# A change to a kernel

A Trainium2 kernel in raw Bass. Each change is traced through the code before it is run; then its result is given, and at the end why.

## The inputs

From the reference program:

~~~python
D_MODEL = 1024
BATCH = 1
SEQ = 1024
DEPTH = 2
DEC_BATCH = 8
DEC_SEQ = 1
PAST_LEN = 2048
PAGE_SIZE = 128
HEAD_DIM = 64
MIX_WIDTH = D_MODEL
N_HEADS = MIX_WIDTH // HEAD_DIM
H_A = N_HEADS // 2
H_B = N_HEADS - H_A
W_A = H_A * HEAD_DIM
W_B = H_B * HEAD_DIM
DILATED_PATTERNS = ((128, 1), (512, 4), (2048, 16))
WIN_MAX = max(w for w, _ in DILATED_PATTERNS)
BAND_BLOCK = 128
ROPE_THETA = 500000.0
ROT_DIM = HEAD_DIM // 4
MLSTM_CHUNK = 128
D_FF = 11 * D_MODEL // 4
CONV_W = 3
PLE_DIM = 256
RMS_EPS = 1e-6
NEG_INF = -1e30
IN_SPLITS = (W_A, 2 * W_A, 3 * W_A, 3 * W_A + W_B, 3 * W_A + 2 * W_B, 3 * W_A + 3 * W_B, 3 * W_A + 4 * W_B)
IN_COLS = 3 * W_A + 4 * W_B + 2 * H_B
kernel_name = 'dilated_mlstm_hybrid_step'
_drawn_inputs = setup_inputs
def setup_inputs(seed: int = 0) -> dict:
    key = jax.random.key(seed)
    ks = jax.random.split(key, 28)
    f32 = jnp.float32
    nrm = lambda k, shape, scale: jax.random.normal(k, shape, f32) * scale
    gain = lambda k, shape: 1.0 + 0.05 * jax.random.normal(k, shape, f32)
    w_buf = min(WIN_MAX, PAST_LEN)
    b_gates = jnp.concatenate([nrm(ks[10], (DEPTH, H_B), 0.1),
                               3.0 + 2.0 * jax.random.uniform(ks[11], (DEPTH, H_B), f32)], axis=-1)
    return {
        'x_prompt': nrm(ks[0], (BATCH, SEQ, D_MODEL), 1.0),
        'x_sample': nrm(ks[1], (DEC_BATCH, DEC_SEQ, D_MODEL), 1.0),
        'cache_win_k': nrm(ks[2], (DEPTH, DEC_BATCH, w_buf, H_A, HEAD_DIM), 1.0),
        'cache_win_v': nrm(ks[3], (DEPTH, DEC_BATCH, w_buf, H_A, HEAD_DIM), 1.0),
        'state_C': nrm(ks[4], (DEPTH, DEC_BATCH, H_B, HEAD_DIM, HEAD_DIM), 0.1),
        'state_n': nrm(ks[5], (DEPTH, DEC_BATCH, H_B, HEAD_DIM), 0.5),
        'state_m': nrm(ks[6], (DEPTH, DEC_BATCH, H_B), 0.5),
        'state_conv': nrm(ks[7], (DEPTH, DEC_BATCH, CONV_W - 1, D_FF), 1.0),
        'p_prompt': nrm(ks[8], (DEPTH, BATCH, SEQ, PLE_DIM), 1.0),
        'p_sample': nrm(ks[9], (DEPTH, DEC_BATCH, DEC_SEQ, PLE_DIM), 1.0),
        'norm_mix': gain(ks[12], (DEPTH, D_MODEL)),
        'w_in': nrm(ks[13], (DEPTH, D_MODEL, IN_COLS), D_MODEL ** -0.5),
        'q_norm': gain(ks[14], (DEPTH, HEAD_DIM)),
        'k_norm': gain(ks[15], (DEPTH, HEAD_DIM)),
        'b_gates': b_gates,
        'out_norm_a': gain(ks[16], (DEPTH, W_A)),
        'out_norm_b': gain(ks[17], (DEPTH, W_B)),
        'w_out': nrm(ks[18], (DEPTH, MIX_WIDTH, D_MODEL), MIX_WIDTH ** -0.5),
        'norm_ffn': gain(ks[19], (DEPTH, D_MODEL)),
        'w_up': nrm(ks[20], (DEPTH, D_MODEL, 2 * D_FF), D_MODEL ** -0.5),
        'conv_w': nrm(ks[21], (DEPTH, CONV_W, D_FF), CONV_W ** -0.5),
        'conv_b': nrm(ks[22], (DEPTH, D_FF), 0.02),
        'w_down': nrm(ks[23], (DEPTH, D_FF, D_MODEL), D_FF ** -0.5),
        'norm_ple': gain(ks[24], (DEPTH, D_MODEL)),
        'w_ple_gate': nrm(ks[25], (DEPTH, D_MODEL, D_MODEL), D_MODEL ** -0.5),
        'w_ple_proj': nrm(ks[26], (DEPTH, PLE_DIM, D_MODEL), PLE_DIM ** -0.5),
    }
def setup_inputs(seed=0):
    import zlib
    import numpy as np
    out = dict(_drawn_inputs(seed))
    spreads = {}
    factors = {'conv_b': 3.434, 'norm_ple': 4.709}
    for name, (base, spread) in spreads.items():
        noise = np.random.default_rng([zlib.crc32(name.encode()), seed]).standard_normal(out[name].shape)
        drawn = base * np.exp(spread * noise) if base else spread * noise
        out[name] = __import__('jax').numpy.asarray(drawn.astype(out[name].dtype))
    for name, factor in factors.items():
        out[name] = (out[name] * factor).astype(out[name].dtype)
    return out
~~~

## The kernel

This version passes the check below. Parts that the changes do not touch are left out, as marked.

~~~python
from contextlib import ExitStack
import math
import numpy as np
import concourse.bass as bass
from concourse import mybir
F32 = mybir.dt.float32
F32R = mybir.dt.float32r
I32 = mybir.dt.int32
ALU = mybir.AluOpType
ACT = mybir.ActivationFunctionType
AX = mybir.AxisListType
P = 128
D = 1024
KT = D // P
SEQ = 1024
DEPTH = 2
NB = 8
TOK = SEQ + NB
NT = SEQ // P
CH = TOK // 3
PAST = 2048
HD = 64
NH = 8
WA = NH * HD
PAIRS = NH // 2
# ... lines 26 to 29 left out
CW = 3
PLE = 256
# ... lines 32 to 34 left out
WBLK = 2048
NSLOT = 4
PIECES = 4
ZW = 4 * P + 2
VO = 2 * P
OG = VO + 2 * (HD + 1)
DIL = ((128, 1), (512, 4), (2048, 16))
NVEC = 2 * NB + CW + 1
GCOL = 3 * P
def rows(t):
    return P if t < NT else NB
# ... lines 46 to 55 left out
GEMM_IN = 0
GEMM_OUT = GEMM_IN + 2 * PAIRS * (NT + 1)
GEMM_FFN = GEMM_OUT + 24
GEMM_PLE = GEMM_FFN + 36 * FG
GEMM_ALL = GEMM_PLE + 48
# ... lines 61 to 76 left out
BLOCKS = block_list()
NBLK = len(BLOCKS)
B_IN, B_OUT, B_FFN = 0, 4 * PAIRS, 4 * PAIRS + 4
B_PLE = B_FFN + 3 * FG
def raw_value(g):
    return 16 * sum(BLOCKS[m % NBLK][2] for m in range(g % NSLOT, g + 1, NSLOT))
# ... lines 83 to 128 left out
    return 2 if t % 2 or t == NT else 0
# ... lines 130 to 141 stand in the diff
    sc_exp_in=1, sc_exp=1, sa_done=1, sa_stored=16, mem_done=1, mh_stored=32, cst_in=16, cst_out=48,
    ys_in=48, yt_ready=9, yn_done=9, yh_done=18, yl_done=18, yst_in0=32, yst_in1=32, yst_in2=32, yst_in3=32, wo_done=24,
# ... lines 144 to 149 left out
def since(l):
    def at(sem, v):
        return sem, l * PER[sem.name] + v
    return at
# ... lines 154 to 156 left out
    def __call__(self, ins, sem=None, wait=True):
        sem = self.step if sem is None else sem
# ... lines 159 to 163 left out
def build(nc, A, O):
    with ExitStack() as ctx:
        def sb(name, shape, dt=F32, stack=ctx):
            return stack.enter_context(nc.sbuf_tensor(name, shape, dt))
        def sem(name):
            return ctx.enter_context(nc.semaphore(name))
        def shared(name, shape, before, stack=ctx):
# ... lines 171 to 174 left out
        lo, lof = shared("lo", [P, KT, TOK], "vectors")
        whi = sb("whi", [P, NSLOT, WBLK], F32R)
        wlo, raw = shared("wlo", [P, NSLOT, WBLK], "raw")
        raw = raw[:, :].rearrange("p (s n) -> p s n", s=NSLOT)
# ... lines 179 to 189 left out
        ssq = sb("ssq", [P, 2 * (NT + 1)])
        yrs = sb("yrs", [P, 2 * (NT + 1)])
        yt2 = sb("yt2", [P, 2 * (NT + 1)])
        rope = sb("rope", [P, NT + 1, 4 * RH])
        one1 = sb("one1", [P, 1])
        eps = sb("eps", [P, 1])
        mid = ctx.enter_context(ExitStack())
        zt = sb("zt", [P, 2, NT + 1, ZW], F32, mid)
        rowr = sb("rowr", [P, SEQ], F32, mid)
        att = sb("att", [P, 4096], F32, mid)
        kvb = sb("kvb", [P, 4, WA], F32, mid)
        yb = sb("yb", [P, NT, P], F32, mid)
        kT = sb("kT", [P, SEQ], F32, mid)
# ... lines 203 to 208 left out
        den = sb("den", [P, 2], F32, mid)
        mx = sb("mx", [P, 2], F32, mid)
        dsum = sb("dsum", [P, 3, 2], F32, mid)
        oa = sb("oa", [P, P], F32, mid)
# ... lines 213 to 218 stand in the diff
        sv = sb("sv", [HD, 2, HD], F32, mid)
        heads = sb("heads", [HD, NH], F32, mid)
        mz = sb("mz", [P, 3 * HD], F32, mid)
        mn = sb("mn", [P, HD], F32, mid)
        mt = sb("mt", [P, HD], F32, mid)
        mh = sb("mh", [P, 2, HD // 2], F32, mid)
        mg = sb("mg", [P, 16], F32, mid)
# ... lines 226 to 230 left out
        X = sb("X", [P, KT, TOK], F32, late)
# ... lines 232 to 252 left out
        fin_turned, fin_evac_a, fin_evac_v = sem("fin_turned"), sem("fin_evac_a"), sem("fin_evac_v")
# ... lines 254 to 260 stand in the diff
            "ss_ready", "rstd_done", "rcol_ready", "rcol_done")]
        gz_abs, gz_ln, lf_done, gates_read = [sem(n) for n in ("gz_abs", "gz_ln", "lf_done", "gates_read")]
        z_done, qk_norm, qk_ssq, qk_rs, turned, q_evac, k_evac = [sem(n) for n in (
# ... lines 264 to 278 stand in the diff
        kq_used, st_ready, sp_max, sp_exp, pj_ready, pj_back, pj_done = [sem(n) for n in (
# ... lines 280 to 283 left out
        v_used, so_done, sc_exp_in, sc_exp = [sem(n) for n in ("v_used", "so_done", "sc_exp_in", "sc_exp")]
        sa_done, sa_stored, mem_done, mh_stored = sem("sa_done"), sem("sa_stored"), sem("mem_done"), sem("mh_stored")
        cst_in, cst_out = sem("cst_in"), sem("cst_out")
        ys_in, yt_ready, yn_done, yh_done, yl_done = [sem(n) for n in (
            "ys_in", "yt_ready", "yn_done", "yh_done", "yl_done")]
        yst_in = [sem(f"yst_in{s}") for s in range(4)]
# ... lines 290 to 297 left out
        def weight_sources(g):
# ... lines 299 to 303 left out
            if kind == "in":
                p, half = j // 2, j % 2
                first, cnt = (0, 3) if p < PAIRS else (3, 4)
# ... lines 307 to 333 left out
        def cs_rows(l, r, n):
            return lof[r:r + n, l * DFF:(l + 1) * DFF]
        def gst_rows(a, n=KT):
            return lof[a:a + n, DEPTH * DFF:DEPTH * DFF + P]
        Cs, Ct = [lof[:, j * 2048:(j + 1) * 2048].rearrange("p (v k) -> p v k", k=HD) for j in (0, 1)]
        sm = lof[0:HD, 7168:7168 + 385]
        pZ = lof[:, 5632:5632 + 3 * WA]
        sown = lof[0:HD, 4096:4096 + WA].rearrange("p (h d) -> p h d", h=NH)
        zb = lof[0:HD, 7760:7760 + 3 * HD].rearrange("p (s d) -> p s d", s=3)
        small = lof[0:HD, 7960:7960 + 16]
        sall = att[:, 3840:3840 + 3 * HD].rearrange("p (r b h) -> p r b h", r=3, b=NB)
        def value_place(i):
            s = i % 19
            if s >= 16:
                return lof[:, 4096 + (s - 16) * WA:4096 + (s - 15) * WA]
            return hif[:, s * WA:(s + 1) * WA]
        def y_stage(t):
            if t < 2:
                return kvb[:, 2 * t:2 * t + 2, :].rearrange("p a c -> p (a c)")
            a = (3 if t == NT else (t - 2) % 4) * D
            return att[:, a:a + D]
# ... lines 355 to 360 left out
        def _(sp):
# ... lines 362 to 398 left out
            for l in range(DEPTH):
                at = since(l)
                B = l * NBLK
                sp.dma_start(O["conv_s"][l][:, 0, :], A["state_conv"][l][:, 1, :]).then_inc(cs_copied, 16)
                sp.wait_ge(*at(x_spilled, 64))
                sp.wait_ge(*at(split_lo, 24))
                sp.wait_ge(*at(sq_used, 24))
# ... lines 406 to 411 stand in the diff
                    if p < PAIRS:
                        sp.wait_ge(*at(qk_norm, 3 * (p + 1)))
                    sp.wait_ge(*at(z_done, (NT + 1) * (p + 1)))
                    for c in range(2):
                        sp.dma_start(Zd[first + c, :, cols], zt[0:NB, z, NT, c * P:(c + 1) * P]).then_inc(z_stored[z], 16)
                    vv = zt[0:NB, z, NT, VO:OG].rearrange("p (e d) -> p e d", e=2)[:, :, 0:HD]
                    sp.dma_start(Zd[first + 2, :, cols].rearrange("b (e d) -> b e d", e=2), vv).then_inc(z_stored[z], 16)
# ... lines 419 to 444 left out
                def cached(name, b, r):
                    win, dil = DIL[r]
                    src = A[name][l, b].rearrange("w h d -> w (h d)")
# ... lines 448 to 472 left out
                for p in range(PAIRS, 2 * PAIRS - 1):
                    h2 = p % PAIRS
                    if p == PAIRS:
# ... lines 476 to 480 left out
                        for g in range(1, 4):
                            sp.dma_start(rowr[32 * g:32 * g + NH, :], rowr[0:NH, :]).then_inc(r_in, 16)
                        sp.dma_start(Gd[0], gz[0:NB, NT, 0:NH]).then_inc(mg_stored, 16)
                        sp.dma_start(Gd[1], gz[0:NB, NT, NH:2 * NH]).then_inc(mg_stored, 16)
                        m_row = att[0:NH, 3 * SEQ + SEQ - 1:4 * SEQ]
                        sp.dma_start(O["m_p"][l].rearrange("z h -> h z"), m_row).then_inc(mg_stored, 16)
                    for i in range(max(2, NT * h2), NT * (h2 + 1)):
# ... lines 488 to 496 stand in the diff
                last = 2 * PAIRS - 1
                sp.wait_ge(*at(gemm_done, GEMM_OUT))
                sp.dma_start(lof[:, 0:2048], A["state_C"][l].rearrange("b h (x v) k -> (b h x) (v k)", x=2)).then_inc(cst_in, 16)
                sp.wait_ge(*at(z_stored[0], stored_value(last - 1)))
                sp.wait_ge(*at(z_stored[1], stored_value(last - 2) + 48))
                for j in range(3):
                    sp.dma_start(zb[:, j, :], Zd[j].rearrange("b (h d) -> (b h) d", d=HD)).then_inc(zb_in, 16)
                for x in range(2):
                    for j in range(2):
                        sp.dma_start(mz[x:P:2, j * HD:(j + 1) * HD], Zd[3 + j].rearrange("b (h d) -> (b h) d", d=HD)).then_inc(mz_in, 16)
                        sp.dma_start(mg[x:P:2, j:j + 1], Gd[j].rearrange("b h -> (b h)").rearrange("(q a) -> q a", a=1)).then_inc(mz_in, 16)
                    sp.dma_start(mg[x:P:2, 2:3], A["state_m"][l].rearrange("b h -> (b h)").rearrange("(q a) -> q a", a=1)).then_inc(mz_in, 16)
                    sp.dma_start(mn[x:P:2, :], A["state_n"][l].rearrange("b h k -> (b h) k")).then_inc(mz_in, 16)
                sp.dma_start(mz[:, 2 * HD:2 * HD + 32], Zd[5].rearrange("b (r d) -> (b r) d", d=32)).then_inc(mz_in, 16)
                for i in range(19):
# ... lines 512 to 525 stand in the diff
                for i in range(19, 24):
                    sp.wait_ge(*at(v_used, i - 18))
                    load_values(i)
                sp.wait_ge(*at(mem_done, 1))
                sp.dma_start(O["C_s"][l].rearrange("b h (x v) k -> (b h x) (v k)", x=2), lof[:, 0:2048]).then_inc(cst_out, 16)
                sp.dma_start(O["n_s"][l].rearrange("b h k -> (b h) k"), mn[0:P:2, :]).then_inc(cst_out, 16)
                sp.dma_start(O["m_s"][l].rearrange("b h -> (b h)").rearrange("(q a) -> q a", a=1), mg[0:P:2, 3:4]).then_inc(cst_out, 16)
                sp.dma_start(Hd.rearrange("b (r d) -> (b r) d", d=32), mh[:, 0, :]).then_inc(mh_stored, 16)
                sp.dma_start(Sd[1].rearrange("b (r d) -> (b r) d", d=32), mh[:, 1, :]).then_inc(mh_stored, 16)
# ... lines 535 to 541 stand in the diff
                    sp.wait_ge(*at(yt_ready, t - 3))
                    load_y(t)
                sp.wait_ge(*at(mh_stored, 32))
                sp.wait_ge(*at(yt_ready, 6))
                sp.dma_start(y_stage(NT)[0:NB, WA:D], Sd[1]).then_inc(ys_in, 16)
# ... lines 547 to 599 left out
        def _(pool):
            def split(g):
                s, used = g % NSLOT, BLOCKS[g % NBLK][3]
                pool.wait_ge(w_hi, g + 1)
                n = used // PIECES
                for x in range(PIECES):
                    r = slice(x * n, (x + 1) * n)
                    pool.tensor_tensor(out=wlo[:, s, r], in0=raw[:, s, r], in1=whi[:, s, r].bitcast(F32),
                                       op=ALU.subtract).then_inc(w_split, 1)
            pool.memset(ones[:, :], 1.0).then_inc(const_set, 1)
            pool.memset(eps[:, :], EPS).then_inc(const_set, 1)
            pool.memset(one1[:, :], 1.0).then_inc(const_set, 1)
# ... lines 612 to 619 stand in the diff
                nc.tensor.matmul(out, a_lo, b_hi, start=first, stop=False)
                nc.tensor.matmul(out, a_hi, b_lo, start=False, stop=False)
                return nc.tensor.matmul(out, a_hi, b_hi, start=False, stop=last)
            def split_done(g):
                pe.wait_ge(w_split, PIECES * (g + 1))
# ... lines 625 to 659 left out
            for l in range(DEPTH):
                at = since(l)
                B = l * NBLK
# ... lines 663 to 817 left out
                for q in range(PAIRS):
# ... lines 819 to 823 left out
                    def kq(c):
                        if c:
                            pe.wait_ge(*at(sc_done, NT * q + c))
                        for e in range(2):
                            r = slice(HD * e, HD * e + HD)
                            mm = nc.tensor.matmul(ps[:, e, 0:P], kT[r, c * P:(c + 1) * P],
# ... lines 830 to 843 stand in the diff
                            nc.tensor.matmul(ps[0:HD, 6, :], pZ[:, a:a + HD], value_place(i), start=(i == 0), stop=(i == 23)).then_inc(v_used, 1)
# ... lines 845 to 910 left out
                pe.wait_ge(*at(n_read, NT * PAIRS))
                pe.wait_ge(*at(ct_done, PAIRS))
# ... lines 913 to 918 stand in the diff
                        pe.wait_ge(*at(yl_done, 2 * n))
# ... lines 920 to 923 left out
                def turn_embedding(t):
# ... lines 925 to 930 left out
                    src = ylf[:, t * PLE:(t + 1) * PLE] if t < NT else yhf[0:NB, 0:PLE]
# ... lines 932 to 1041 left out
            for t in range(NT + 1):
# ... lines 1043 to 1046 left out
                for k in range(KT):
                    mm = nc.tensor.transpose(ps[0:m, 2 * (t % 2) + k // 4, (k % 4) * P:(k % 4 + 1) * P], X[:, k, tok(t)], ident[:, :])
                mm.then_inc(fin_turned, 1)
# ... lines 1050 to 1058 stand in the diff
                sem, value = at(sq_used, 24 * i + n - 1)
                if value > 0:
                    act.wait_ge(sem, value)
                do(nc.scalar.activation(sq[:, n % 2, :], X[:, k, col(c)], ACT.Square), sq_ready, wait=False)
            def high(l, i, c, k):
                n = (3 * l + i) * KT + k
                do(nc.scalar.activation(hi[:, k, col(c)], X[:, k, col(c)], ACT.Identity, scale=gains[:, n:n + 1]), split_hi, wait=False)
# ... lines 1066 to 1080 left out
            for l in range(DEPTH):
                at = since(l)
                B = l * NBLK
                def z_evac(p, t):
                    m = rows(t)
                    z = p % 2
                    if t == 0 and p >= 2:
                        act.wait_ge(*at(z_stored[z], stored_value(p - 2)))
                        if p - 2 < PAIRS:
# ... lines 1090 to 1096 stand in the diff
                    src = ps[0:m, z_bank(p, t), :]
                    r = rcol[0:m, t:t + 1]
                    do(nc.scalar.activation(zt[0:m, z, t, 0:2 * P], src[:, 0:2 * P], ACT.Identity, scale=r), wait=False)
                    if p >= PAIRS:
                        do(nc.scalar.activation(zt[0:m, z, t, OG:ZW], src[:, 3 * P:4 * P], ACT.Identity, scale=r), wait=False)
# ... lines 1102 to 1106 left out
                def evac_third(p, x):
                    act.wait_ge(*at(turned, 2 * (3 * p + x) + 1))
                    q3 = qkA[p % 2][0][:, third(x), :]
                    src = ps[:, 6, 0:q3.shape[1] * P].rearrange("p (t n) -> p t n", n=P)
# ... lines 1111 to 1115 left out
                def probabilities(p, u):
# ... lines 1117 to 1120 left out
                    do(nc.scalar.activation(s, s, ACT.Exp, scale=SCALE, bias=nm[:, g % 2:g % 2 + 1],
                                             accum_out=dsum[:, g // 2 % 3, g % 2:g % 2 + 1]), p_done, wait=False)
# ... lines 1123 to 1150 left out
                for p in range(PAIRS):
                    for u in range(NU):
# ... lines 1153 to 1167 left out
                        if u in (3, 5):
                            round_block(B + 2 * (p + 2) + u // 5)
                        if p == 0 and u == 9:
# ... lines 1171 to 1181 stand in the diff
                        if q + 1 < PAIRS:
                            for t in tiles(first, last):
                                z_evac(p + 1, t)
                    if q == 0:
                        act.wait_ge(*at(gc_ready, 1))
# ... lines 1187 to 1193 stand in the diff
                    if q:
                        act.wait_ge(*at(n_ready, NT * q))
                    for c in range(NT):
                        do(nc.scalar.activation(att[:, 2 * SEQ + c * P:2 * SEQ + (c + 1) * P], ps[:, 3 + c // 4, (c % 4) * P:(c % 4 + 1) * P],
                                                ACT.Exp, bias=mpb[:, q, c:c + 1]), iw_done if c == NT - 1 else None, wait=False)
                    next_tiles(10, 14)
                    act.wait_ge(*at(rm_done, 2 * (q + 1)))
                    for c in range(NT):
                        for e in range(2):
                            d = att[:, e * SEQ + c * P:e * SEQ + (c + 1) * P]
# ... lines 1204 to 1223 stand in the diff
                        do(nc.scalar.activation(hi[:, 4 * j:4 * j + 4, tok(t)], z, ACT.Copy), yh_done)
                def embedding_high(t):
                    m = rows(t)
# ... lines 1227 to 1313 left out
        def _(dve):
            v = nc.vector
            do = Steps(dve, dve_step)
            def rsqrt(y, t, s, count, done):
                e, r = count * EPS, float(count) ** 0.5
                bits = y.bitcast(I32)
                do(v.tensor_scalar(y, s, e, None, ALU.add))
                do(v.tensor_scalar(bits, bits, 1, None, ALU.logical_shift_right))
                do(v.tensor_scalar(bits, bits, -1, 0x5F375A00, ALU.mult, ALU.add))
                for n in range(3):
                    do(v.scalar_tensor_tensor(out=t, in0=y, scalar=-0.5, in1=y, op0=ALU.mult, op1=ALU.mult))
                    do(v.scalar_tensor_tensor(out=t, in0=s, scalar=e, in1=t, op0=ALU.add, op1=ALU.mult))
                    if n < 2:
                        do(v.scalar_tensor_tensor(out=y, in0=t, scalar=1.5, in1=y, op0=ALU.add, op1=ALU.mult))
                do(v.tensor_scalar(t, t, r, 1.5 * r, ALU.mult, ALU.add))
                do(v.tensor_tensor(out=y, in0=y, in1=t, op=ALU.mult), done)
# ... lines 1330 to 1360 left out
            for l in range(DEPTH):
# ... lines 1362 to 1395 left out
                for c in range(3):
                    row_rstd(at, 0, c)
                    dve.wait_ge(*at(rcol_ready, c + 1))
                    own = [t for t in range(NT + 1) if chunk_of(t) == c]
# ... lines 1400 to 1425 left out
                def evac_third(p, x):
                    dve.wait_ge(*at(turned, 2 * (3 * p + x) + 2))
                    k3 = qkA[p % 2][1][:, third(x), :]
                    src = ps[:, 6, 0:k3.shape[1] * P].rearrange("p (t n) -> p t n", n=P)
                    do(v.tensor_copy(k3, src), k_evac, wait=False)
                def evac_k(p):
                    for half in range(2):
                        dve.wait_ge(*at(turned, 2 * turned_value(p, half)))
# ... lines 1434 to 1443 stand in the diff
                        do(v.tensor_tensor(out=ssum, in0=ssum, in1=yt2[:, own], op=ALU.add))
                def masked(p, u):
# ... lines 1446 to 1454 left out
                    src = ps[:, 2 * e:2 * e + 2, :].rearrange("p b n -> p (b n)")[:, 0:n]
# ... lines 1456 to 1510 left out
                def sample_max():
                    dve.wait_ge(*at(zb_in, 48))
                    do(v.tensor_tensor(out=sv[:, 0, :], in0=zb[:, 0, :], in1=zb[:, 1, :], op=ALU.mult))
                    do(v.tensor_reduce(out=small[:, 4:5], in_=sv[:, 0, :], axis=AX.X, op=ALU.add))
                    do(v.tensor_scalar(sm[:, 384:385], small[:, 4:5], float(np.log(3.0) / SCALE), None, ALU.add))
                    dve.wait_ge(*at(st_ready, 1))
                    do(v.tensor_copy(sm[:, 0:384], ps[0:HD, 6, 0:384]))
                    do(v.tensor_reduce(out=small[:, 4:5], in_=sm, axis=AX.X, op=ALU.max))
                    do(v.tensor_scalar(small[:, 10:11], small[:, 4:5], -SCALE, None, ALU.mult), sp_max)
                def sample_weights():
                    dve.wait_ge(*at(sp_exp, 1))
# ... lines 1522 to 1530 stand in the diff
                        do(v.tensor_copy(own, src), pj_done if r == 2 else None, wait=False)
                ig_, lf_, m0_, m1_ = (mg[:, j:j + 1] for j in range(4))
                iw_, ws_, em_ = (mg[:, j:j + 1] for j in (7, 8, 9))
# ... lines 1534 to 1568 left out
                for q in range(PAIRS):
                    p = PAIRS + q
                    if q == 0:
# ... lines 1572 to 1583 left out
                        do(v.tensor_tensor(out=rowr[0:NH, :], in0=bb, in1=mm_, op=ALU.subtract), rows_done)
                        dve.wait_ge(*at(gc_ready, 1))
# ... lines 1586 to 1602 stand in the diff
                        dve.wait_ge(*at(n_ready, NT * q))
# ... lines 1604 to 1607 left out
                    for e in range(2):
                        dve.wait_ge(*at(rb_ready, 2 * q + e + 1))
                        rb = (ps[:, 0:2, :], ps[:, 2:6:3, :])[e].rearrange("p b (c t) -> p b c t", t=P)
                        for j in range(2):
                            do(v.tensor_tensor(out=att[:, e * SEQ + j * 512:e * SEQ + (j + 1) * 512].rearrange("p (c t) -> p c t", t=P),
                                               in0=rb[:, j], in1=causal[:, :].unsqueeze(1).to_broadcast([P, 4, P]), op=ALU.add),
                               rm_done if j else None, wait=(j == 1))
# ... lines 1615 to 1666 left out
                    for c in range(NT):
# ... lines 1668 to 1684 stand in the diff
                        elif c == 4:
                            memory_keys()
                        elif c == 5:
                            memory_output()
                        elif c == 6:
# ... lines 1690 to 1714 stand in the diff
                    do(v.tensor_reduce(out=sv[:, 1, :], in_=sown.rearrange("p h d -> p d h"), axis=AX.X, op=ALU.add))
                    do(v.tensor_tensor(out=sv[:, 0, :], in0=sv[:, 0, :], in1=sv[:, 1, :], op=ALU.add), sa_done)
                def sample_norm():
# ... lines 1718 to 1723 left out
                    own = slice(NT, 2 * NT + 2, NT + 1)
# ... lines 1725 to 1737 left out
                def add_out(c, o):
                    j = KT * c + o
                    dve.wait_ge(*at(gemm_done, GEMM_OUT + j + 1))
# ... lines 1741 to 1761 stand in the diff
                            dve.wait_ge(*at(x_back[o // 4], 16))
# ... lines 1763 to 1780 left out
                def up_tile(i, o):
                    f = 2 * i + o
                    u = 3 * f
                    first = f == 0
                    tap = [cvec[:, l, f, 2 * NB + j:2 * NB + j + 1] for j in range(CW)]
                    bias = cvec[:, l, f, 2 * NB + CW:NVEC]
# ... lines 1787 to 1801 left out
                    def scale(c):
# ... lines 1803 to 1914 left out
def kernel(**inputs):
# ... lines 1916 to 1919 left out
    arrays, A, O = {}, {}, {}
# ... lines 1921 to 1923 left out
        A[name] = nc.dram_tensor(f"in_{name}", a.shape, mybir.dt.from_np(a.dtype), kind="ExternalInput").ap()
    for name, shape in OUTS:
        O[name] = nc.dram_tensor(f"out_{name}", shape, F32, kind="ExternalOutput").ap()
# ... lines 1927 to 1929 left out
~~~

## The check

Each version is built for the chip and then run in the instruction-level simulator with its race detector on. The run must end, and the outputs must be finite and agree with the reference within bounds. A version can fail by a data race, a semaphore race, a deadlock, NaN or inf, wrong values, a read of memory that it has not written, or a refusal by the build. The simulator fills memory that was never written with NaN and refuses most reads of bytes that still belong to an earlier tile. The race detector takes semaphore waits and drains, with what follows from them, as order. Queue order serves between TensorE's matmuls and transposes, except in the row-tile case below; on another engine it does not order a compute instruction's write after an earlier compute instruction's read, whatever the distance. It also counts as data races, when nothing orders them, two engines on one PSUM bank and 32-partition quadrant, reads included; two matmuls from different row tiles of one tiling mode into one bank and quadrant; and two Pool instructions in which different Q7 cores both read or both write the same 16 partitions, the cores being counted from each operand's start partition. A wait on an engine's compute instruction covers its earlier compute instructions. Most reads of SBUF or PSUM bytes last written under another tensor's name are refused, padding included.

## Change 1, to the kernel above

~~~diff
--- before.py
+++ after.py
@@ -130,12 +130,12 @@
 def tiles(first, last):
     return [t for t in range(NT + 1) if first < KT * (t + 1) <= last]
 PER = dict(
-    w_hi=NBLK, w_split=NBLK * PIECES, gemm_done=GEMM_ALL, vec_in=32, x_spilled=64, x_back0=16, x_back1=16, ygain_in=48,
+    w_hi=NBLK, w_split=NBLK * PIECES, gemm_done=GEMM_ALL, vec_in=32, x_spilled=64, x_back0=16, x_back1=16, ygain_in=16, gout_in=32,
     split_hi=72, split_lo=72, sq_ready=72, sq_used=72, ss_ready=9, rstd_done=9, rcol_ready=3, rcol_done=3,
     gz_abs=1, gz_ln=1, lf_done=1, gates_read=9, z_done=72, qk_norm=12, qk_ssq=12, qk_rs=12, turned=40, q_evac=20, k_evac=20,
     s_ready=32, s_masked=64, p_done=64, t0_ready=64, t1_ready=32, pt0=64, pt1=32, o_ready=32, oc_done=32, ob_ready=32, o_read=32,
-    o_exp=4, yb_done=4, yb_stored0=64, yb_stored1=112, z_stored0=384, z_stored1=384, gr_ready=1, rows_done=1, iw_done=4, gc_ready=1,
-    uc_done=1, em_done=1, mg_stored=48, r_in=48, ib_ready=4, rb_ready=8, ib_used=4, rm_done=8, d_done=64, og_done=4,
+    o_exp=4, ysq_done=32, yb_done=32, ya_rs=1, ya_done=8, pz_set=1, yb_stored0=64, yb_stored1=112, z_stored0=384, z_stored1=384, gr_ready=1, rows_done=1, iw_done=4, gc_ready=1,
+    uc_done=1, em_done=1, mg_stored=48, r_in=48, ib_ready=4, rb_ready=8, ib_used=4, rm_done=8, d_done=64,
     a_ready=32, sc_done=32, ws_done=32, n_ready=32, n_read=32, u_ready=32, c_upd=36, ct_ready=4, ct_done=4,
     c_stored=192, zb_in=48, mz_in=208, mo_in=16, kq_used=24, st_ready=1, sp_max=1, sp_exp=1, pj_ready=1, pj_back=1, pj_done=1,
     k_in0=192, k_in1=192, v_in0=96, v_in1=96, v_in2=96, v_in3=96, q_in0=64, q_in1=64, v_used=24, so_done=1,
@@ -213,6 +213,8 @@
         qs36 = sb("qs36", [P, 3, 4 * (NT + 1)], F32, mid)
         cwb = sb("cwb", [P, NT], F32, mid)
         cT = sb("cT", [HD, P], F32, mid)
+        gout = sb("gout", [P, KT], F32, mid)
+        ysq = sb("ysq", [P, PAIRS, NT], F32, mid)
         with ExitStack() as first:
             mask = sb("mask", [P, SEQ], F32, first)
         Cst2 = sb("Cst2", [P, 2, 2 * (HD + 1)], F32, mid)
@@ -254,7 +256,7 @@
         act_step, dve_step = sem("act_step"), sem("dve_step")
         raw_in = [sem(f"raw_in{s}") for s in range(NSLOT)]
         w_hi, w_split, gemm_done = sem("w_hi"), sem("w_split"), sem("gemm_done")
-        vec_in, x_spilled, ygain_in = [sem(n) for n in ("vec_in", "x_spilled", "ygain_in")]
+        vec_in, x_spilled, ygain_in, gout_in = [sem(n) for n in ("vec_in", "x_spilled", "ygain_in", "gout_in")]
         x_back = [sem("x_back0"), sem("x_back1")]
         split_hi, split_lo, sq_ready, sq_used = [sem(n) for n in ("split_hi", "split_lo", "sq_ready", "sq_used")]
         ss_ready, rstd_done, rcol_ready, rcol_done = [sem(n) for n in (
@@ -264,15 +266,15 @@
             "z_done", "qk_norm", "qk_ssq", "qk_rs", "turned", "q_evac", "k_evac")]
         s_ready, s_masked, p_done, t0_ready, t1_ready, pt0, pt1, o_ready, oc_done, ob_ready, o_read = [sem(n) for n in (
             "s_ready", "s_masked", "p_done", "t0_ready", "t1_ready", "pt0", "pt1", "o_ready", "oc_done", "ob_ready", "o_read")]
-        o_exp = sem("o_exp")
-        yb_done = sem("yb_done")
+        o_exp, ysq_done, yb_done, ya_rs, ya_done, pz_set = [sem(n) for n in (
+            "o_exp", "ysq_done", "yb_done", "ya_rs", "ya_done", "pz_set")]
         yb_stored = [sem("yb_stored0"), sem("yb_stored1")]
         z_stored = [sem("z_stored0"), sem("z_stored1")]
         gr_ready, rows_done, iw_done, gc_ready, uc_done, em_done, mg_stored = [sem(n) for n in (
             "gr_ready", "rows_done", "iw_done", "gc_ready", "uc_done", "em_done", "mg_stored")]
         r_in = sem("r_in")
-        ib_ready, rb_ready, ib_used, rm_done, d_done, og_done = [sem(n) for n in (
-            "ib_ready", "rb_ready", "ib_used", "rm_done", "d_done", "og_done")]
+        ib_ready, rb_ready, ib_used, rm_done, d_done = [sem(n) for n in (
+            "ib_ready", "rb_ready", "ib_used", "rm_done", "d_done")]
         a_ready, sc_done, ws_done, n_ready, n_read, u_ready, c_upd, ct_ready, ct_done, c_stored = [sem(n) for n in (
             "a_ready", "sc_done", "ws_done", "n_ready", "n_read", "u_ready", "c_upd", "ct_ready", "ct_done", "c_stored")]
         zb_in, mz_in, mo_in = sem("zb_in"), sem("mz_in"), sem("mo_in")
@@ -406,6 +408,8 @@
                 sp.wait_ge(*at(rstd_done, 3))
                 sp.dma_start(mask[:, :], A["c_mask"]).then_inc(vec_in, 16)
                 sp.dma_start(causal[:, :], A["c_causal"]).then_inc(vec_in, 16)
+                for h, name in enumerate(("out_norm_a", "out_norm_b")):
+                    sp.dma_start(gout[:, 4 * h:4 * h + 4], A[name][l].rearrange("(k p) -> p k", p=P)).then_inc(gout_in, 16)
                 def store_pair(p):
                     z, h2, first = p % 2, p % PAIRS, 0 if p < PAIRS else 3
                     cols = slice(h2 * P, h2 * P + P)
@@ -488,9 +492,9 @@
                         load_keys(i)
                     load_pair(p + 3)
                     store_pair(p + 1)
-                    sp.wait_ge(*at(og_done, h2 + 1))
+                    sp.wait_ge(*at(o_exp, h2 + 1))
                     sp.dma_start(Zd[6, :, h2 * P:h2 * P + P], zt[0:NB, p % 2, NT, OG:ZW]).then_inc(z_stored[p % 2], 16)
-                    sp.wait_ge(*at(yb_done, h2 + 1))
+                    sp.wait_ge(*at(yb_done, NT * (h2 + 1)))
                     yv = Yd[0:SEQ, p * P:p * P + P].rearrange("(t p) c -> p t c", p=P)
                     sp.dma_start(yv, yb[:, :, :]).then_inc(yb_stored[1], 16)
                     store_memory(h2)
@@ -512,14 +516,12 @@
                     load_values(i)
                 sp.wait_ge(*at(rb_ready, 2 * PAIRS))
                 sp.dma_start(heads[:, :], A["c_heads"]).then_inc(ygain_in, 16)
-                for h, name in enumerate(("out_norm_a", "out_norm_b")):
-                    sp.dma_start(rowr[:, h * WA:(h + 1) * WA], A[name][l:l + 1, :].to_broadcast([P, WA])).then_inc(ygain_in, 16)
                 sp.dma_start(X[:, 0:4, :], Xd[:, 0:4, :]).then_inc(x_back[0], 16)
                 sp.wait_ge(*at(yb_stored[0], 16 * PAIRS))
                 sp.wait_ge(*at(yb_stored[1], 16 * last))
                 load_y(0)
                 load_y(1)
-                sp.wait_ge(*at(og_done, PAIRS))
+                sp.wait_ge(*at(o_exp, PAIRS))
                 sp.dma_start(Zd[6, :, WA - P:WA], zt[0:NB, last % 2, NT, OG:ZW]).then_inc(z_stored[last % 2], 16)
                 sp.wait_ge(*at(z_stored[1], stored_value(last)))
                 sp.dma_start(mz[:, 2 * HD + 32:3 * HD], Zd[6].rearrange("b (r d) -> (b r) d", d=32)).then_inc(mo_in, 16)
@@ -535,7 +537,7 @@
                 sp.wait_ge(*at(n_ready, NT * PAIRS))
                 for t in range(2, 6):
                     load_y(t)
-                sp.wait_ge(*at(yb_done, PAIRS))
+                sp.wait_ge(*at(yb_done, NT * PAIRS))
                 sp.dma_start(X[:, 4:KT, :], Xd[:, 4:KT, :]).then_inc(x_back[1], 16)
                 store_memory(PAIRS - 1)
                 for t in (6, 7):
@@ -612,8 +614,29 @@
             pool.memset(gz[:, :, :], 0.0).then_inc(const_set, 1)
             pool.memset(ssq[:, :], 1.0).then_inc(const_set, 1)
             pool.memset(rcol[:, :], 1.0).then_inc(const_set, 1)
-            for g in range(DEPTH * NBLK):
-                split(g)
+            for l in range(DEPTH):
+                at = since(l)
+                B = l * NBLK
+                def gated(q, first, last):
+                    pool.wait_ge(*at(o_exp, q + 1))
+                    for c in range(first, last):
+                        pool.wait_ge(*at(ysq_done, NT * q + c + 1))
+                        pool.tensor_tensor(out=yb[:, c, :], in0=yb[:, c, :], in1=zt[:, (PAIRS + q) % 2, c, OG:ZW],
+                                           op=ALU.mult).then_inc(yb_done, 1)
+                for n in range(2 * PAIRS + 4):
+                    split(B + n)
+                for q in range(PAIRS):
+                    n = 2 * (PAIRS + q) + 4
+                    if q + 1 == PAIRS:
+                        pool.wait_ge(*at(gemm_done, GEMM_OUT))
+                        pool.memset(pZ, 0.0).then_inc(pz_set, 1)
+                    gated(q, 0, 2)
+                    split(B + n)
+                    gated(q, 2, 5)
+                    split(B + n + 1)
+                    gated(q, 5, NT)
+                for n in range(B_OUT + 4, NBLK):
+                    split(B + n)
         @block.tensor
         def _(pe):
             def three(out, a_hi, a_lo, b_hi, b_lo, first, last):
@@ -830,14 +853,14 @@
                                                   qT[r, c * P:(c + 1) * P], start=True, stop=True)
                         mm.then_inc(a_ready, 1)
                     def sample_values(c):
-                        if c == 1:
+                        if c == 2:
                             pe.wait_ge(*at(pj_ready, 1))
                             for r in range(3):
                                 mm = nc.tensor.transpose(ps[:, 7, r * HD:(r + 1) * HD], sm[:, r * P:(r + 1) * P], ident[0:HD, 0:HD])
                             mm.then_inc(pj_back, 1)
-                        elif c == 2:
+                        elif c == 3:
                             pe.wait_ge(*at(pj_done, 1))
-                        for i in range(4 * c - 8, 4 * c - 4) if c >= 2 else ():
+                        for i in range(5 * c - 15, min(3 * NB, 5 * c - 10)) if c >= 3 else ():
                             b, r = divmod(i, 3)
                             a = r * WA + b * HD
                             pe.wait_ge(*at(v_in[i // 6], 96))
@@ -913,6 +936,8 @@
                 def turn_y(t):
                     m = rows(t)
                     pe.wait_ge(*at(yn_done, t + 1))
+                    if t < NT:
+                        pe.wait_ge(*at(ya_done, t + 1))
                     if t >= 2:
                         n = min(t - 1, NT - 1) + t // NT
                         pe.wait_ge(*at(yh_done, 2 * n))
@@ -1050,9 +1075,18 @@
         @block.scalar
         def _(act):
             do = Steps(act, act_step)
-            def round_block(g):
+            def scale_block(g, first, last):
+                s = g % NSLOT
+                act.wait_ge(raw_in[s], raw_value(g))
+                act.wait_ge(gout_in, 32 * (g // NBLK + 1))
+                for k in range(first, last):
+                    w = raw[:, s, k * 256:(k + 1) * 256]
+                    do(nc.scalar.activation(w, w, ACT.Identity, scale=gout[:, k:k + 1]), wait=(k + 1 == last))
+            def round_block(g, scaled=False):
                 s, used = g % NSLOT, BLOCKS[g % NBLK][3]
                 act.wait_ge(raw_in[s], raw_value(g))
+                if BLOCKS[g % NBLK][0] == "out" and not scaled:
+                    scale_block(g, 0, KT)
                 do(nc.scalar.activation(whi[:, s, 0:used], raw[:, s, 0:used], ACT.Copy), w_hi, wait=False)
             def square(at, i, n):
                 c, k = squares_order(i)[n]
@@ -1090,7 +1124,7 @@
                             act.wait_ge(*at(o_ready, NT * (p - 1)))
                         else:
                             act.wait_ge(*at(n_ready, NT * (p - 1 - PAIRS)))
-                            act.wait_ge(*at(yb_done, p - 1 - PAIRS))
+                            act.wait_ge(*at(yb_done, NT * (p - 1 - PAIRS)))
                     if p == 0:
                         act.wait_ge(*at(gates_read, t + 1))
                     act.wait_ge(*at(gemm_done, GEMM_IN + p * (NT + 1) + t + 1))
@@ -1171,11 +1205,23 @@
                             act.wait_ge(*at(gz_abs, 1))
                             do(nc.scalar.activation(gt[:, :, :], gt[:, :, :], ACT.Exp, scale=-1.0))
                             do(nc.scalar.activation(gt[:, :, :], gt[:, :, :], ACT.Ln, bias=one1[:, :]), gz_ln)
-                def output_exp(p):
+                def output_gates(p):
                     act.wait_ge(*at(z_done, (NT + 1) * (p + 1)))
-                    og = zt[:, p % 2, :, OG:ZW]
-                    do(nc.scalar.activation(og[:, 0:NT, :], og[:, 0:NT, :], ACT.Exp, scale=-1.0), wait=False)
-                    do(nc.scalar.activation(og[0:NB, NT, :], og[0:NB, NT, :], ACT.Exp, scale=-1.0), o_exp, wait=False)
+                    own = [zt[:, p % 2, 0:NT, OG:ZW], zt[0:NB, p % 2, NT, OG:ZW]]
+                    for og in own:
+                        do(nc.scalar.activation(og, og, ACT.Exp, scale=-1.0), wait=(og is own[1]))
+                    for og in own:
+                        do(nc.scalar.activation(og, og, ACT.Ln, bias=one1[0:og.shape[0], :]), wait=(og is own[1]))
+                    for og in own:
+                        do(nc.scalar.activation(og, og, ACT.Exp, scale=-1.0), o_exp if og is own[1] else None, wait=False)
+                def output_squares(q, c):
+                    act.wait_ge(*at(n_read, NT * q + c + 1))
+                    do(nc.scalar.activation(oa[:, :], yb[:, c, :], ACT.Square, accum_out=ysq[:, q, c:c + 1]), ysq_done)
+                def y_first(t):
+                    act.wait_ge(*at(ya_rs, 1))
+                    act.wait_ge(*at(yst_in[t % 4], 16 * (t // 4 + 1)))
+                    y = y_stage(t)[:, 0:WA]
+                    do(nc.scalar.activation(y, y, ACT.Identity, scale=yrs[:, t:t + 1]), ya_done, wait=False)
                 for q in range(PAIRS):
                     p = PAIRS + q
                     def next_tiles(first, last):
@@ -1187,7 +1233,7 @@
                         act.wait_ge(*at(uc_done, 1))
                         do(nc.scalar.activation(em[:, :, :], ps[:, 4, 64:128].rearrange("p (c h) -> p c h", c=NT), ACT.Exp, scale=-1.0), em_done)
                     if q + 1 == PAIRS:
-                        output_exp(p)
+                        output_gates(p)
                     evac_q(p)
                     next_tiles(0, 10)
                     act.wait_ge(*at(ib_ready, q + 1))
@@ -1204,20 +1250,34 @@
                             h = 2 * q + e
                             do(nc.scalar.activation(d, d, ACT.Exp, bias=uc[:, c, h:h + 1]), d_done, wait=False)
                     next_tiles(14, ahead_b(0))
-                    if q + 1 < PAIRS:
-                        output_exp(p)
                     if q + 1 == PAIRS:
                         act.wait_ge(*at(sp_max, 1))
                         do(nc.scalar.activation(sm, sm, ACT.Exp, scale=SCALE, bias=small[:, 10:11], accum_out=small[:, 11:12]), sp_exp)
                     for c in range(NT):
                         next_tiles(ahead_b(c), ahead_b(c + 1))
-                        if c == 2:
+                        if c == 3 and q + 1 < PAIRS:
+                            output_gates(p)
+                        if c:
+                            output_squares(q, c - 1)
+                        n = B + 2 * (p + 2)
+                        if q < 2 and c == 2:
                             round_pair(p + 2)
-                    if q + 1 == PAIRS:
-                        act.wait_ge(*at(sc_exp_in, 1))
-                        do(nc.scalar.activation(mg[:, 7:10], mg[:, 7:10], ACT.Exp), sc_exp)
+                        elif q >= 2 and c in (1, 4):
+                            scale_block(n + c // 4, 0, KT // 2)
+                        elif q >= 2 and c in (2, 5):
+                            scale_block(n + c // 5, KT // 2, KT)
+                        elif q >= 2 and c in (3, 6):
+                            round_block(n + c // 6, True)
+                        if q + 1 == PAIRS and c == 4:
+                            act.wait_ge(*at(sc_exp_in, 1))
+                            do(nc.scalar.activation(mg[:, 7:10], mg[:, 7:10], ACT.Exp), sc_exp)
+                        if q + 1 == PAIRS and c >= 6:
+                            y_first(c - 6)
+                    output_squares(q, NT - 1)
                 def y_high(t):
                     m = rows(t)
+                    if 2 <= t + 1 < NT:
+                        y_first(t + 1)
                     act.wait_ge(*at(yt_ready, t + 1))
                     for j in range(2):
                         z = ps[:, y_bank(t) + j, 0:4 * m].rearrange("p (k m) -> p k m", k=4)
@@ -1434,10 +1494,9 @@
                         do(v.tensor_copy(kT[:, half * 512:(half + 1) * 512], ps[:, (0, 5)[half], :]), k_evac, wait=False)
                 def y_squares(p, place, own):
                     sqv = place[:, 0:(own.stop - own.start) * P].rearrange("p (t c) -> p t c", c=P)
-                    a = p // PAIRS * (NT + 1)
-                    ssum = ssq[:, a + own.start:a + own.stop]
+                    ssum = ssq[:, own]
                     do(v.tensor_tensor(out=sqv, in0=yb[:, own, :], in1=yb[:, own, :], op=ALU.mult))
-                    if p % PAIRS == 0:
+                    if p == 0:
                         do(v.tensor_reduce(out=ssum, in_=sqv, axis=AX.X, op=ALU.add))
                     else:
                         do(v.tensor_reduce(out=yt2[:, own], in_=sqv, axis=AX.X, op=ALU.add))
@@ -1522,9 +1581,9 @@
                     do(v.reciprocal(small[:, 12:13], small[:, 11:12]))
                     do(v.tensor_scalar(sm, sm, small[:, 12:13], None, ALU.mult), pj_ready)
                     do(v.tensor_scalar(sv[:, 0, :], zb[:, 2, :], sm[:, 384:385], None, ALU.mult))
-                    do(v.memset(pZ, 0.0))
                 def sample_turned():
                     dve.wait_ge(*at(pj_back, 1))
+                    dve.wait_ge(*at(pz_set, 1))
                     for r in range(3):
                         src = ps[:, 7, r * HD:(r + 1) * HD].rearrange("p (b h) -> p b h", b=NB)
                         own = lof[:, 5632 + r * WA:5632 + r * WA + NB * (HD + NH)].rearrange("p (b x) -> p b x", b=NB)[:, :, 0:NH]
@@ -1586,17 +1645,10 @@
                         do(v.tensor_copy(mpb[:, :, :], ps[:, 4, 128:128 + PAIRS * NT].rearrange("p (q c) -> p q c", q=PAIRS)), wait=False)
                         do(v.tensor_copy(uc[:, :, :], ps[:, 4, 0:64].rearrange("p (c h) -> p c h", c=NT)), uc_done)
                         dve.wait_ge(*at(mg_stored, 48))
-                    def output_gate(t):
-                        og = zt[0:rows(t), p % 2, t, OG:ZW]
-                        do(v.tensor_scalar(og, og, 1.0, None, ALU.add))
-                        do(v.reciprocal(og, og), og_done if t == NT else None)
                     last = q + 1 == PAIRS
                     evac_k(p)
                     if last:
-                        dve.wait_ge(*at(o_exp, q + 1))
-                        for t in range(NT + 1):
-                            output_gate(t)
-                        sample_max()
+                        rsqrt(yrs[:, 0:NT], yt2[:, 0:NT], ssq[:, 0:NT], WA, ya_rs)
                     dve.wait_ge(*at(q_evac, turned_value(p, 1)))
                     dve.wait_ge(*at(iw_done, q + 1))
                     if q:
@@ -1668,17 +1720,15 @@
                         finish(c)
                         if c + 1 < NT:
                             prepare(c + 1)
-                        if c == 0 and not last:
-                            dve.wait_ge(*at(o_exp, q + 1))
-                            output_gate(NT)
                         if not last:
-                            output_gate(c)
                             if c + 1 == NT:
                                 store_turned()
                             sample_keys(NT * q + c)
                         elif c == 0:
+                            sample_max()
+                        elif c == 1:
                             sample_weights()
-                        elif c == 1:
+                        elif c == 2:
                             sample_turned()
                         elif c == 3:
                             memory_gates()
@@ -1690,25 +1740,25 @@
                             memory_update()
                     if last:
                         store_turned()
-                    y_squares(p, kT[:, :], slice(0, NT))
-                    do(v.tensor_tensor(out=yb[:, :, :], in0=yb[:, :, :], in1=zt[:, p % 2, 0:NT, OG:ZW], op=ALU.mult), yb_done)
-                rsqrt(yrs[:, :], yt2[:, :], ssq[:, :], WA, None)
-                dve.wait_ge(*at(ygain_in, 48))
+                dve.wait_ge(*at(ysq_done, NT * PAIRS))
+                own = slice(NT + 1, 2 * NT + 1)
+                do(v.tensor_reduce(out=ssq[:, own], in_=ysq[:, :, :].rearrange("p q t -> p t q"), axis=AX.X, op=ALU.add))
+                rsqrt(yrs[:, own], yt2[:, own], ssq[:, own], WA, None)
+                dve.wait_ge(*at(yb_done, NT * PAIRS))
                 def normalise(t):
                     m = rows(t)
                     y = y_stage(t)
+                    rs = yrs[0:m, NT + 1 + t:NT + 2 + t]
                     if t < NT:
                         dve.wait_ge(*at(yst_in[t % 4], 16 * (t // 4 + 1)))
-                        parts = [(0, y[:, 0:WA], 0), (1, y[:, WA:D - P], WA), (1, yb[:, t, :], D - P)]
+                        do(v.tensor_scalar(y[:, WA:D - P], y[:, WA:D - P], rs, None, ALU.mult), wait=False)
+                        do(v.tensor_scalar(y[:, D - P:D], yb[:, t, :], rs, None, ALU.mult), yn_done, wait=False)
                     else:
-                        parts = [(0, y[0:m, 0:WA], 0), (1, y[0:m, WA:D], WA)]
-                    for x, (h, src, a) in enumerate(parts):
-                        n = src.shape[-1]
-                        do(v.scalar_tensor_tensor(out=y[0:m, a:a + n], in0=src, scalar=yrs[0:m, h * (NT + 1) + t:h * (NT + 1) + t + 1],
-                                                  in1=rowr[0:m, a:a + n], op0=ALU.mult, op1=ALU.mult),
-                           yn_done if x + 1 == len(parts) else None, wait=False)
+                        do(v.tensor_scalar(y[0:m, 0:WA], y[0:m, 0:WA], yrs[0:m, NT:NT + 1], None, ALU.mult), wait=False)
+                        do(v.tensor_scalar(y[0:m, WA:D], y[0:m, WA:D], rs, None, ALU.mult), yn_done, wait=False)
                 def sample_out():
                     dve.wait_ge(*at(v_used, 3 * NB))
+                    dve.wait_ge(*at(ygain_in, 16))
                     do(v.tensor_tensor(out=sown, in0=ps[0:HD, 6, :].rearrange("p (h d) -> p h d", h=NH),
                                        in1=heads[:, :].unsqueeze(2).to_broadcast([HD, NH, HD]), op=ALU.mult), so_done)
                 def sample_sum():
@@ -1741,21 +1791,23 @@
                     x = X[:, o, col(c)]
                     do(v.tensor_tensor(out=x, in0=x, in1=ps[:, 4 + j % 3, 0:CH], op=ALU.add), wo_done, wait=False)
                 normalise(0)
-                sample_out()
-                sample_sum()
+                normalise(1)
                 for t in range(3):
-                    normalise(t + 1)
+                    normalise(t + 2)
                     if t == 0:
                         dve.wait_ge(*at(cst_out, 48))
+                    if t == 2:
+                        sample_out()
                     y_low(t)
+                sample_sum()
                 for c in range(3):
                     if c:
                         add_square(at, 1, KT * c - 1)
                         for k in range(KT):
                             low(at, l, 1, c - 1, k)
                     for o in range(KT):
-                        if c == 0 and o + 4 < NT:
-                            normalise(o + 4)
+                        if c == 0 and o + 5 < NT:
+                            normalise(o + 5)
                         if c == 0 and o + 3 < NT:
                             y_low(o + 3)
                         if c == 0 and o % 4 == 0:
~~~

### Trace

1. Hunks in order.
- `PER`: `ygain_in` 48→16, `yb_done` 4→32, new `gout_in=32`, `ysq_done=32`, `ya_rs=1`, `ya_done=8`, `pz_set=1`; `og_done` goes.
- `sb`: `gout` [P,8] and `ysq` [P,4,8], 160 bytes per partition, plus the semaphores.
- SP: loads `gout`; waits on `o_exp` instead of `og_done`; `yb_done` is counted per tile; the gain rows in `rowr` go.
- Pool: `split` is interleaved with `gated` (`yb *= zt` gate), and `memset(pZ)` moves here.
- PE: `sample_values` is shifted by one chunk; `turn_y` waits on `ya_done`.
- ACT: `scale_block` on `raw`, `output_gates`, `output_squares` (scratch `oa`), `y_first`.
- DVE: `output_gate`, the squares and the gain multiply go; `sample_max`, `sample_weights` and `sample_turned` come later; `sample_out` and `sample_sum` move behind `y_low` calls.

2. Counts. `gout_in`: two DMAs × 16 = 32 per layer, and ACT waits for `32 * (g // NBLK + 1)`. `ysq_done` and `yb_done`: 8 × 4 = 32. `ya_done`: `y_first(0)`, `y_first(1)` in the chunk loop, then `y_high(1)`..`y_high(6)` give tiles 2..7, total 8, in order. `pz_set`: one per layer. All match.

3. Does Pool still split every block once, in order? The first loop covers 0..11. Then `n = 2*(PAIRS+q)+4` gives 12, 14, 16, 18, each with n+1. The tail runs from `B_OUT + 4` = 20. ACT uses `n = B + 2*(p+2)`: for q=2, p=6, block 16, the first "out" block; for q=3, block 18. Both scale at c=1,2 and 4,5 and round at 3 and 6. `scale_block(.., KT//2, KT)` ends with a waited step, and that wait covers the earlier chunks. The numbering closes.

4. Can Pool and ACT block each other? Pool waits for `o_exp` q+1, raised at c==3 (or at the head of q=3), then for `ysq_done` up to q*8+2, raised at ACT c=2. `split(B+n)` needs `w_hi` from c=2 or 3. `z_evac(6, 0)` in q=1 waits for `yb_done` 8, which needs only ACT work of q=0 and splits 12 and 13, both rounded at q=0 c=2. No cycle.

5. Does the gate multiply race with a reuse of `zt`? `z_evac` waits for `yb_done` `NT * (p - 1 - PAIRS)`, so pair p-2 has been multiplied. SP passes `yb_done` 24 before the first half of X is loaded and waits for 32 before the second. If X lies over `zt`, Pool's reads are behind those waits. Pool reads and writes SBUF only, which suits it, since the Trainium skill's PSUM page states that GpSimd cannot touch PSUM.

6. `pZ` memset on Pool. It waits for `gemm_done` GEMM_OUT, so `lo` is no longer read by the input GEMM. `sample_turned` waits for `pz_set` before it writes the weights, and PE reads `pZ` after `pj_done`. Closed.

7. Sample shift. `sample_weights` moves to c=1 and `sample_values(2)` waits for `pj_ready`; `sample_turned` moves to c=2 and `sample_values(3)` waits for `pj_done`. The spacing is unchanged. Values: c=3 gives 0..4, c=6 gives 15..19, c=7 gives 20..23, so 24 in all. ACT waits for `sp_max` ahead of its chunk loop, while DVE raises it after `finish(0)` and `prepare(1)`; ACT's d tiles are already done and its loop has no `next_tiles` work for q=3, so DVE is not shown to need anything behind that wait.

8. Normalisation columns. `rsqrt` over 0:8 serves the A half, 9:17 the B half; `sample_norm` takes columns 8 and 17. `normalise(NT)` reads 8 and 9+8=17. The gate exp(-ln(1+exp(-x))) is the sigmoid. Both agree.

9. Tail order on DVE. Old: `normalise(0)`, `sample_out()`, `sample_sum()`, and only then the first `y_low`. New: `normalise(0)`, `normalise(1)`, `normalise(2)`, `y_low(0)`, `normalise(3)`, `y_low(1)`, `normalise(4)`, `sample_out()`, `y_low(2)`, `sample_sum()`. Question: which bytes does `sown` share with what `y_low` writes?

10. `lo, lof = shared("lo", [P, KT, TOK], "vectors")` puts two names on one buffer of 8 × 1032 = 8256 words. `sown = lof[0:HD, 4096:4096 + WA]` is words 4096..4607 on partitions 0..63. The body of `y_low` is left out. Its partner `y_high` writes `hi[:, 4*j:4*j+4, tok(t)]`, and the `cst_out` wait just before `y_low(0)` guards `lof[:, 0:2048]`, so it fills `lo[:, k, tok(t)]`. For k=4 the row starts at word 4128: tile 0 is 4128..4255, tile 1 4256..4383, tile 2 4384..4511. All three lie inside `sown`.

11. Consequences by hand. `sample_out` writes all 512 words of `sown` after `y_low(0)` and `y_low(1)`: on partitions 0..63 the low halves of k=4 for tokens 0..255 are replaced by masked attention products. `y_low(2)` then writes words 4384..4511, that is, offsets 288..415 of `sown`, parts of heads 4 and 6 and all of head 5. `sample_sum` next reads `sown.rearrange("p h d -> p d h")`, including those words, last written under `lo`. Does a line separate them? The new `ygain_in` and the `v_used` waits concern `heads` and PE; `cst_out` concerns the C state. Nothing moves `sown` elsewhere.

12. Later, PE reads `lo` for the first output chunk (tokens 0..343, k=4), whose tiles 0 and 1 on partitions 0..63 were last written through `lof`. So the overlap is hit twice, on every schedule, as DVE's program order fixes it.

13. Kind of failure. `sample_sum` reads bytes last written under another tensor's name, which the simulator refuses. Whether `y_low` waits for its own write is in left-out lines; if not, that read could also be reported as a race. Were the names not told apart, the numbers would be wrong. The refused read is the certain one, since `lo` (F32R) and the F32 vectors are separate names over one address range. The forecast is a refused read at `sample_sum`, with a race as the runner-up.

Verdict before the run: it reads memory that it has not written, or goes out of bounds (chance of passing: 6 in 100).

### Result

The version failed with a data race.

~~~text
RaceCondition: Single-core race (core 0)
WRITE(vectors) without proper synchronization with prior op WRITE(lo) which is DVE instruction #1082, but this WRITE is only synchronized with DVE instructions through #1078.
Prior Instruction I-28976 : DVE TensorTensor wait:S[yh_done]>=2 out=[dt.float32r@lo_set+4128:[[8256, 128], [1032, 4], [1, 128]]] in=[dt.float32@ps_set+512:[[4096, 128], [1, 512]], dt.float32@hi_set+4128:[[8256, 128], [1032, 4], [1, 128]]] op=AluOpType.subtract  update:S[yl_done]++1
Current Instruction I-28989 : DVE TensorTensor wait:S[ygain_in]>=16 out=[dt.float32@vectors_set+4096:[[8256, 64], [1, 512]]] in=[dt.float32@ps_set+3072:[[4096, 64], [1, 512]], dt.float32@heads_set:[[8, 64], [1, 8], [0, 64]]] op=AluOpType.mult  update:S[so_done]++1
~~~

## Trying a fix

Steps 9 to 11 found it. `lo_set+4128` (I-28976, `yl_done`, DVE #1082) is `y_low(0)` at k=4; `vectors_set+4096` (I-28989, `so_done`) is `sample_out` writing `sown`, synchronised only through #1078. Both sample steps must precede the first `y_low`; another wait would still lose data.

~~~diff
--- before.py
+++ after.py
@@ -1797,8 +1797,7 @@
                     if t == 0:
                         dve.wait_ge(*at(cst_out, 48))
-                    if t == 2:
                         sample_out()
+                        sample_sum()
                     y_low(t)
-                sample_sum()
                 for c in range(3):
                     if c:
~~~

`sown` is now written and read before `y_low(0)` takes its words, so neither the reported write pair nor the overwritten reduction remains. Three tiles are still normalised first. `v_used` and `ygain_in` do not depend on `y_low`, and no count or space total moves, so a deadlock is unlikely. The remaining risk is a second fault, later in the layer or in layer 1, that this stop hid: the new Pool gate, `pZ` and `ya_done` paths. Chance of passing: 80 in 100.

The patched version passed the check.

The pass confirms that running `sample_out()` and `sample_sum()` ahead of `y_low(0)` cures the fault: the scratch is written and read before `lo` takes those words. No chip run was made. "Both sample steps must precede the first `y_low`" is too strong, since scratch outside `lo` would also serve. Of the delay that the change gave the two sample steps, the patch gives up the part behind `normalise(3)`, `normalise(4)` and the first `y_low` calls.

## Why change 1 failed

The rule comes from the message and the check's text: two compute instructions that write the same bytes need synchronisation, even on one engine such as DVE; among compute instructions queue order alone serves only between TensorE's matmuls and transposes, except in the row-tile case that the check names. Before the change, `sample_out()` and `sample_sum()` ran ahead of every `y_low` in their layer.

A chip is harmed even if the writes land in order: attention products replace low halves of tokens 0..255 that the first output chunk multiplies, and `y_low(2)` overwrites part of `sown` before `sample_sum` reads it. This follows from the code; not run.

The trace in hindsight. Steps 9 to 12 found the right pair of buffers, and their numbers recount correctly. Step 13 went wrong: "The refused read is the certain one". It ranked a read in `sample_sum` first, though step 11 had already described an earlier collision. Step 11 then listed the waits, `ygain_in`, `v_used` and `cst_out`, none of which concerns DVE's own earlier writes, but asked only what separates the later read.

Pairing the two writes first, in program order, would have put the race ahead: between `y_low(0)` and `sample_out` the printed lines show `normalise` with `wait=False`, and its only printed wait is on `yst_in`, a DMA count. The body of `y_low` is left out, so its missing wait is confirmed only by the message.

Step 5 is not shown false, but it leaves a reason out: `yb_done` at 24 does not cover the last pair's multiply, which only the later wait for 32 covers. That pair's gate is in the second half of `zt`, which starts at word 9 × 514 = 4626; the first half of X is 4 × 1032 = 4128 words and does not reach it if both buffers start at one address, which the printed lines do not show. The patched version passed with these lines as they were.

To carry over. When a block that uses scratch aliased onto another buffer is moved past that buffer's writers, compare the word ranges and check the first write-after-write pair for a completion wait, before any later read. Then ask whether the earlier data is still needed, since a wait orders the two writes but does not keep what the first one wrote.
